# Even split of the 640 token columns over two PSUM banks in the gated branch mix (gate products, branch output products, sigmoid and mix multiply)

A Trainium2 kernel in raw Bass, reviewed for correctness before it was run.

## The reference

~~~python
import jax, jax.numpy as jnp
from jax import lax
import numpy as np
D_MODEL = 1024
BATCH = 1
SEQ = 128
DEPTH = 2
DEC_BATCH = 1
DEC_SEQ = 512
PAST_LEN = 128
GRID_W = 64
BLOCK = 128
ROPE_BASE = 10000.0
EPS = 1e-6
N_Q_HEADS = 8
N_KV_HEADS = 2
HEAD_DIM = 64
ATT_Q = N_Q_HEADS * HEAD_DIM
ATT_KV = N_KV_HEADS * HEAD_DIM
N_RET_HEADS = 4
RET_DK = 128
RET_DV = 128
RET_W = N_RET_HEADS * RET_DK
N_MLP_GROUPS = 4
MLP_W = 512
MLP_GC = MLP_W // N_MLP_GROUPS
N_BRANCH = 3
IN_COLS = ATT_Q + 2 * ATT_KV + 4 * RET_W + 2 * MLP_W + N_BRANCH * D_MODEL
N_MOD = 6
N_EXPERTS = 16
N_EXPERT_GROUPS = 4
EXPERTS_PER_GROUP = N_EXPERTS // N_EXPERT_GROUPS
TOP_K = 2
EXPERT_FF = 512
MOE_BLOCK = 128
kernel_name = 'hybrid_diffusion_prefix_trunk_step'
def rms_norm(x, g):
    xf = x.astype(jnp.float32)
    y = xf * lax.rsqrt(jnp.mean(xf * xf, axis=-1, keepdims=True) + EPS)
    return (y * g.astype(jnp.float32)).astype(x.dtype)
def axial_rope(rows, dim):
    r = jnp.repeat(jnp.arange(rows, dtype=jnp.float32), GRID_W)
    col = jnp.tile(jnp.arange(GRID_W, dtype=jnp.float32), rows)
    half = dim // 2
    inv = ROPE_BASE ** (-jnp.arange(0, half, 2, dtype=jnp.float32) / half)
    ar = r[:, None] * inv
    ac = col[:, None] * inv
    ang = jnp.concatenate([ar, ar, ac, ac], axis=-1)
    return jnp.cos(ang), jnp.sin(ang)
def apply_rope(x, cos, sin):
    x1, x2, x3, x4 = jnp.split(x, 4, axis=-1)
    rot = jnp.concatenate([-x2, x1, -x4, x3], axis=-1)
    return (x * cos[:, None, :] + rot * sin[:, None, :]).astype(x.dtype)
def modulation(cond, w, b):
    m = jnp.einsum('bd,de->be', jax.nn.silu(cond), w) + b
    return [t[:, None, :] for t in jnp.split(m, N_MOD, axis=-1)]
def block_attention(q, k, v):
    B, Sq, Hq, dh = q.shape
    Hkv = k.shape[2]
    G = Hq // Hkv
    qb = q.reshape(B, Sq // BLOCK, BLOCK, Hkv, G, dh).transpose(1, 0, 2, 3, 4, 5)
    scale = dh ** -0.5
    def one_block(qi):
        s = jnp.einsum('bqhgd,bkhd->bhgqk', qi, k, preferred_element_type=jnp.float32) * scale
        p = jax.nn.softmax(s, axis=-1).astype(v.dtype)
        return jnp.einsum('bhgqk,bkhd->bqhgd', p, v)
    o = lax.map(one_block, qb)
    return o.transpose(1, 0, 2, 3, 4, 5).reshape(B, Sq, Hq * dh)
def retention_chunked(q, k, v, log_gamma, s0):
    B, S, H, dk = q.shape
    dv = v.shape[-1]
    N = S // BLOCK
    qc = q.astype(jnp.float32).reshape(B, N, BLOCK, H, dk)
    kc = k.astype(jnp.float32).reshape(B, N, BLOCK, H, dk)
    vc = v.astype(jnp.float32).reshape(B, N, BLOCK, H, dv)
    i = jnp.arange(BLOCK, dtype=jnp.float32)
    diff = i[:, None] - i[None, :]
    dmat = jnp.exp(jnp.where(diff[None] >= 0, diff[None] * log_gamma[:, None, None], -jnp.inf))
    inner = jnp.einsum('bnihd,bnjhd->bnhij', qc, kc) * dmat[None, None]
    o_inner = jnp.einsum('bnhij,bnjhe->bnihe', inner, vc)
    k_dec = kc * jnp.exp((BLOCK - 1 - i)[:, None] * log_gamma)[None, None, :, :, None]
    kv = jnp.einsum('bnjhd,bnjhe->nbhde', k_dec, vc)
    chunk_decay = jnp.exp(BLOCK * log_gamma)[None, :, None, None]
    def step(s, kv_n):
        return chunk_decay * s + kv_n, s
    s_end, s_start = lax.scan(step, s0.astype(jnp.float32), kv)
    q_dec = qc * jnp.exp((i + 1)[:, None] * log_gamma)[None, None, :, :, None]
    o_cross = jnp.einsum('bnihd,nbhde->bnihe', q_dec, s_start)
    return (o_inner + o_cross).reshape(B, S, H, dv), s_end
def bidir_retention(q, k, v, lg_f, lg_b, s0_f, s0_b):
    o_f, s_f = retention_chunked(q, k, v, lg_f, s0_f)
    o_b, s_b = retention_chunked(q[:, ::-1], k[:, ::-1], v[:, ::-1], lg_b, s0_b)
    return o_f + o_b[:, ::-1], s_f, s_b
def head_group_norm(o, g):
    mu = jnp.mean(o, axis=-1, keepdims=True)
    var = jnp.mean(jnp.square(o - mu), axis=-1, keepdims=True)
    y = (o - mu) * lax.rsqrt(var + EPS)
    return y.reshape(o.shape[0], o.shape[1], -1) * g.astype(jnp.float32)
def chunk_mlp(u, v, w_s, b_s, g_norm):
    B, S, _ = u.shape
    vn = rms_norm(v, g_norm).reshape(B, S // BLOCK, BLOCK, N_MLP_GROUPS, MLP_GC)
    f = jnp.einsum('gij,bnjgc->bnigc', w_s, vn) + b_s.T[None, None, :, :, None]
    return u * f.reshape(B, S, MLP_W).astype(u.dtype)
def route(h, w_router, b_router):
    T = h.shape[0]
    scores = jax.nn.sigmoid(jnp.einsum('td,de->te', h, w_router, preferred_element_type=jnp.float32))
    sel = (scores + b_router.astype(jnp.float32)).reshape(T, N_EXPERT_GROUPS, EXPERTS_PER_GROUP)
    group_score = jnp.sum(lax.top_k(sel, TOP_K)[0], axis=-1)
    g_idx = jnp.argmax(group_score, axis=-1)
    in_group = jnp.take_along_axis(sel, g_idx[:, None, None], axis=1)[:, 0]
    _, loc = lax.top_k(in_group, TOP_K)
    eid = g_idx[:, None] * EXPERTS_PER_GROUP + loc
    w = jnp.take_along_axis(scores, eid, axis=-1)
    return eid, w / jnp.sum(w, axis=-1, keepdims=True)
def moe_ffn(h, eid, w, w_gate, w_up, w_down):
    T, D = h.shape
    A = T * TOP_K
    e_flat = eid.reshape(A)
    tok = jnp.arange(A, dtype=jnp.int32) // TOP_K
    order = jnp.argsort(e_flat)
    e_sorted = e_flat[order]
    counts = jnp.bincount(e_flat, length=N_EXPERTS)
    padded = (counts + MOE_BLOCK - 1) // MOE_BLOCK * MOE_BLOCK
    start = jnp.cumsum(counts) - counts
    pend = jnp.cumsum(padded)
    pstart = pend - padded
    dest = pstart[e_sorted] + jnp.arange(A) - start[e_sorted]
    n_blocks = -(-A // MOE_BLOCK) + N_EXPERTS
    P = n_blocks * MOE_BLOCK
    buf_tok = jnp.zeros((P,), jnp.int32).at[dest].set(tok[order])
    xb = h[buf_tok].reshape(n_blocks, MOE_BLOCK, D)
    block_e = jnp.minimum(jnp.searchsorted(pend, jnp.arange(n_blocks) * MOE_BLOCK, side='right'), N_EXPERTS - 1)
    def expert_block(args):
        xi, e = args
        a = jnp.einsum('cd,df->cf', xi, w_gate[e])
        b = jnp.einsum('cd,df->cf', xi, w_up[e])
        return jnp.einsum('cf,fd->cd', jax.nn.silu(a) * b, w_down[e])
    yb = lax.map(expert_block, (xb, block_e)).reshape(P, D)
    contrib = yb[dest] * w.reshape(A)[order][:, None].astype(yb.dtype)
    return jnp.zeros((T, D), h.dtype).at[tok[order]].add(contrib.astype(h.dtype))
def trunk_layer(x, mods, rope_a, rope_r, ctx, lw):
    B, S, _ = x.shape
    shift1, scale1, gate1, shift2, scale2, gate2 = mods
    h = rms_norm(x, lw['norm1']) * (1 + scale1) + shift1
    z = jnp.einsum('bsd,de->bse', h, lw['w_in'])
    sizes = (ATT_Q, ATT_KV, ATT_KV, RET_W, RET_W, RET_W, RET_W, MLP_W, MLP_W, D_MODEL, D_MODEL, D_MODEL)
    cuts = np.cumsum(sizes)[:-1].tolist()
    qa, ka, va, qr, kr, vr, gr, mu, mv, g_att, g_ret, g_mlp = jnp.split(z, cuts, axis=-1)
    qa = rms_norm(qa.reshape(B, S, N_Q_HEADS, HEAD_DIM), lw['q_norm'])
    ka = rms_norm(ka.reshape(B, S, N_KV_HEADS, HEAD_DIM), lw['k_norm'])
    va = va.reshape(B, S, N_KV_HEADS, HEAD_DIM)
    if rope_a is not None:
        qa = apply_rope(qa, *rope_a)
        ka = apply_rope(ka, *rope_a)
    if ctx is None:
        k_all, v_all = ka, va
        s0_f = jnp.zeros((B, N_RET_HEADS, RET_DK, RET_DV), jnp.float32)
        s0_b = s0_f
    else:
        k_ctx, v_ctx, s0_f, s0_b = ctx
        k_all = jnp.concatenate([ka, k_ctx.astype(ka.dtype)], axis=1)
        v_all = jnp.concatenate([va, v_ctx.astype(va.dtype)], axis=1)
    att = block_attention(qa, k_all, v_all)
    qr = qr.reshape(B, S, N_RET_HEADS, RET_DK)
    kr = kr.reshape(B, S, N_RET_HEADS, RET_DK) * (RET_DK ** -0.5)
    vr = vr.reshape(B, S, N_RET_HEADS, RET_DV)
    if rope_r is not None:
        qr = apply_rope(qr, *rope_r)
        kr = apply_rope(kr, *rope_r)
    lg_f = -jnp.exp(lw['ret_decay_fwd'].astype(jnp.float32))
    lg_b = -jnp.exp(lw['ret_decay_bwd'].astype(jnp.float32))
    o, s_f, s_b = bidir_retention(qr, kr, vr, lg_f, lg_b, s0_f, s0_b)
    ret = (head_group_norm(o, lw['ret_gn']) * jax.nn.silu(gr.astype(jnp.float32))).astype(x.dtype)
    cm = chunk_mlp(jax.nn.gelu(mu), jax.nn.gelu(mv), lw['w_spatial'], lw['b_spatial'], lw['mlp_norm'])
    mix = (jax.nn.sigmoid(g_att) * jnp.einsum('bsc,cd->bsd', att, lw['w_att_o'])
           + jax.nn.sigmoid(g_ret) * jnp.einsum('bsc,cd->bsd', ret, lw['w_ret_o'])
           + jax.nn.sigmoid(g_mlp) * jnp.einsum('bsc,cd->bsd', cm, lw['w_mlp_o']))
    x = x + gate1 * jnp.einsum('bsd,de->bse', mix, lw['w_out'])
    h2 = (rms_norm(x, lw['norm2']) * (1 + scale2) + shift2).reshape(B * S, D_MODEL)
    eid, wt = route(h2, lw['w_router'], lw['b_router'])
    y = moe_ffn(h2, eid, wt, lw['w_gate'], lw['w_up'], lw['w_down']).reshape(B, S, D_MODEL)
    x = x + gate2 * y
    return x, ka, va, s_f.astype(x.dtype), s_b.astype(x.dtype)
def setup_inputs(seed: int = 0) -> dict:
    key = jax.random.key(seed)
    ks = jax.random.split(key, 32)
    f32 = jnp.float32
    def nrm(k, shape, scale):
        return jax.random.normal(k, shape, f32) * scale
    decay_base = jnp.log(-jnp.log1p(-(2.0 ** (-5.0 - jnp.arange(N_RET_HEADS, dtype=f32)))))
    return {
        'x_prompt': nrm(ks[0], (BATCH, SEQ, D_MODEL), 1.0),
        'x_sample': nrm(ks[1], (DEC_BATCH, DEC_SEQ, D_MODEL), 1.0),
        'cache_k': nrm(ks[2], (DEC_BATCH, DEPTH, PAST_LEN, N_KV_HEADS, HEAD_DIM), 1.0),
        'cache_v': nrm(ks[3], (DEC_BATCH, DEPTH, PAST_LEN, N_KV_HEADS, HEAD_DIM), 1.0),
        'state_ret_fwd': nrm(ks[4], (DEC_BATCH, DEPTH, N_RET_HEADS, RET_DK, RET_DV), 0.5),
        'state_ret_bwd': nrm(ks[5], (DEC_BATCH, DEPTH, N_RET_HEADS, RET_DK, RET_DV), 0.5),
        'c': nrm(ks[6], (DEC_BATCH, D_MODEL), 1.0),
        'c_ctx': nrm(ks[7], (D_MODEL,), 1.0),
        'w_mod': nrm(ks[8], (DEPTH, D_MODEL, N_MOD * D_MODEL), 0.5 * D_MODEL ** -0.5),
        'b_mod': nrm(ks[9], (DEPTH, N_MOD * D_MODEL), 0.02),
        'norm1': 1.0 + nrm(ks[10], (DEPTH, D_MODEL), 0.02),
        'norm2': 1.0 + nrm(ks[11], (DEPTH, D_MODEL), 0.02),
        'w_in': nrm(ks[12], (DEPTH, D_MODEL, IN_COLS), D_MODEL ** -0.5),
        'q_norm': 1.0 + nrm(ks[13], (DEPTH, HEAD_DIM), 0.02),
        'k_norm': 1.0 + nrm(ks[14], (DEPTH, HEAD_DIM), 0.02),
        'ret_decay_fwd': decay_base[None, :] + nrm(ks[15], (DEPTH, N_RET_HEADS), 0.01),
        'ret_decay_bwd': decay_base[None, :] + nrm(ks[16], (DEPTH, N_RET_HEADS), 0.01),
        'ret_gn': 1.0 + nrm(ks[17], (DEPTH, RET_W), 0.02),
        'mlp_norm': 1.0 + nrm(ks[18], (DEPTH, MLP_W), 0.02),
        'w_spatial': nrm(ks[19], (DEPTH, N_MLP_GROUPS, BLOCK, BLOCK), BLOCK ** -0.5),
        'b_spatial': 1.0 + nrm(ks[20], (DEPTH, N_MLP_GROUPS, BLOCK), 0.02),
        'w_att_o': nrm(ks[21], (DEPTH, ATT_Q, D_MODEL), ATT_Q ** -0.5),
        'w_ret_o': nrm(ks[22], (DEPTH, RET_W, D_MODEL), RET_W ** -0.5),
        'w_mlp_o': nrm(ks[23], (DEPTH, MLP_W, D_MODEL), MLP_W ** -0.5),
        'w_out': nrm(ks[24], (DEPTH, D_MODEL, D_MODEL), D_MODEL ** -0.5),
        'w_router': nrm(ks[25], (D_MODEL, N_EXPERTS), D_MODEL ** -0.5),
        'b_router': nrm(ks[26], (N_EXPERTS,), 0.01),
        'w_gate': nrm(ks[27], (DEPTH, N_EXPERTS, D_MODEL, EXPERT_FF), D_MODEL ** -0.5),
        'w_up': nrm(ks[28], (DEPTH, N_EXPERTS, D_MODEL, EXPERT_FF), D_MODEL ** -0.5),
        'w_down': nrm(ks[29], (DEPTH, N_EXPERTS, EXPERT_FF, D_MODEL), EXPERT_FF ** -0.5),
    }
def reference(x_prompt, x_sample, cache_k, cache_v, state_ret_fwd, state_ret_bwd, c, c_ctx,
              w_mod, b_mod, norm1, norm2, w_in, q_norm, k_norm, ret_decay_fwd, ret_decay_bwd,
              ret_gn, mlp_norm, w_spatial, b_spatial, w_att_o, w_ret_o, w_mlp_o, w_out,
              w_router, b_router, w_gate, w_up, w_down):
    lws = [dict(norm1=norm1[l], norm2=norm2[l], w_in=w_in[l], q_norm=q_norm[l], k_norm=k_norm[l],
                ret_decay_fwd=ret_decay_fwd[l], ret_decay_bwd=ret_decay_bwd[l], ret_gn=ret_gn[l],
                mlp_norm=mlp_norm[l], w_spatial=w_spatial[l], b_spatial=b_spatial[l],
                w_att_o=w_att_o[l], w_ret_o=w_ret_o[l], w_mlp_o=w_mlp_o[l], w_out=w_out[l],
                w_router=w_router, b_router=b_router,
                w_gate=w_gate[l], w_up=w_up[l], w_down=w_down[l]) for l in range(DEPTH)]
    x = x_prompt
    ks, vs, sfs, sbs = [], [], [], []
    for l in range(DEPTH):
        mods = modulation(c_ctx[None, :], w_mod[l], b_mod[l])
        x, k_l, v_l, sf_l, sb_l = trunk_layer(x, mods, None, None, None, lws[l])
        ks.append(k_l)
        vs.append(v_l)
        sfs.append(sf_l)
        sbs.append(sb_l)
    y_prompt = x
    new_k = jnp.stack(ks, axis=1)
    new_v = jnp.stack(vs, axis=1)
    new_sf = jnp.stack(sfs, axis=1)
    new_sb = jnp.stack(sbs, axis=1)
    rows = x_sample.shape[1] // GRID_W
    rope_a = axial_rope(rows, HEAD_DIM)
    rope_r = axial_rope(rows, RET_DK)
    x = x_sample
    for l in range(DEPTH):
        mods = modulation(c, w_mod[l], b_mod[l])
        ctx = (cache_k[:, l], cache_v[:, l], state_ret_fwd[:, l], state_ret_bwd[:, l])
        x, _, _, _, _ = trunk_layer(x, mods, rope_a, rope_r, ctx, lws[l])
    y_sample = x
    return (y_prompt, y_sample, new_k, new_v, new_sf, new_sb)
_drawn_inputs = setup_inputs
def setup_inputs(seed=0):
    import zlib
    import numpy as np
    out = dict(_drawn_inputs(seed))
    spreads = {}
    factors = {'cache_k': 3.056,
     'cache_v': 3.471,
     'q_norm': 13.386,
     'k_norm': 7.987,
     'ret_gn': 20.941,
     'mlp_norm': 10.665,
     'b_spatial': 11.783,
     'norm2': 3.173}
    for name, (base, spread) in spreads.items():
        noise = np.random.default_rng([zlib.crc32(name.encode()), seed]).standard_normal(out[name].shape)
        drawn = base * np.exp(spread * noise) if base else spread * noise
        out[name] = __import__('jax').numpy.asarray(drawn.astype(out[name].dtype))
    for name, factor in factors.items():
        out[name] = (out[name] * factor).astype(out[name].dtype)
    return out
~~~

## The kernel before

This version passed the check below.

Parts that the change does not touch are left out, as marked.

~~~python
from contextlib import ExitStack
import numpy as np
import concourse.bass as bass
from concourse import mybir
F32 = mybir.dt.float32
U32 = mybir.dt.uint32
F32R = mybir.dt.float32r
ALU = mybir.AluOpType
ACT = mybir.ActivationFunctionType
AX = mybir.AxisListType
P = 128
D = 1024
KD = D // P
LAYERS = 2
NT = 5
NS = 4
PROMPT = NT - 1
T = NT * P
GRID_W = 64
EPS = 1e-6
HQ, HKV, DH = 8, 2, 64
HR = 4
NMOD = 6
IN_COLS = 6912
C_QR, C_MU, C_GATE = 768, 2816, 3840
NE, NG, EPG = 16, 4, 4
FF = 512
NBLK = 26
NTAB = NBLK + 2
PAIRS = NE // 2
OVER_PAIRS = (NBLK - NE) // 2
SLOT = 4096
BIG = 1.0e30
DEST, N_OVER, E_OVER = NTAB, NTAB + 2 * NT, NTAB + 2 * NT + 1
OVER = 2 * OVER_PAIRS
BLK_IDX = E_OVER + OVER
STATES = [(0, 0), (0, 1), (0, 2), (1, 3), (1, 2), (1, 1), (0, PROMPT), (1, PROMPT)]
def rope_table(dim):
    rows = NS * P // GRID_W
    r = np.repeat(np.arange(rows, dtype=np.float32), GRID_W)
    c = np.tile(np.arange(GRID_W, dtype=np.float32), rows)
# ... lines 42 to 45 left out
    sign = np.tile(np.repeat([-1.0, 1.0], dim // 4), 2)
# ... lines 47 to 62 left out
PERSISTENT, DISTANCES = shape_tables()
# ... lines 64 to 79 left out
def trunk(nc, I, O):
    with ExitStack() as ctx:
        def sem(name):
            return ctx.enter_context(nc.semaphore(name))
        def signal(name, per, before=0):
            return Signal(sem(name), per, before)
        def sb(name, cols, dt=F32):
            return ctx.enter_context(nc.sbuf_tensor(name, [P, cols], dt))
        mod_dram = nc.dram_tensor("mod_dram", (LAYERS, 2, NMOD, D), F32, kind="Internal").ap()
        x_dram = nc.dram_tensor("x_dram", (T, D), F32, kind="Internal").ap()
        h2_dram = nc.dram_tensor("h2_dram", (T, D), F32, kind="Internal").ap()
        y_dram = nc.dram_tensor("y_dram", (NBLK * P, D), F32, kind="Internal").ap()
# ... lines 92 to 105 left out
        ps = ctx.enter_context(nc.psum_tensor("ps", [P, 8, 512], F32))
# ... lines 107 to 174 left out
        MODT = 2 * NMOD
        MOD_A = 8
# ... lines 177 to 259 left out
        g_p = signal("gate_product", 24)
        g_a = signal("gate_sigmoid", 24)
        o3_p = signal("branch_product", 24)
        mix_v = signal("mix_ready", 24)
        res_in = signal("residual_in", 48)
        w_p = signal("out_product", 10)
# ... lines 266 to 323 left out
        def _(sp):
            def load(s, src, nk, cols):
                sp.dma_start(slot[s][:, 0:nk * cols].rearrange("p (k c) -> p k c", k=nk), src).then_inc(full[s], 16)
            def rows(ap):
                return ap.rearrange("(k p) c -> p k c", p=P)
# ... lines 329 to 343 left out
            def expert(l, e, half):
                for i, (nm, nk, cols) in enumerate((("w_gate", KD, FF), ("w_up", KD, FF), ("w_down", 4, D))):
                    src = I[nm][l:l + 1, bass.ds(e, 1)].rearrange("o e (k p) c -> p (o e k) c", p=P)
                    yield 3 * half + i, src, nk, cols
            def read_before(l, n, j, s):
                if s % 3 < 2:
# ... lines 350 to 353 left out
            for key in plan:
# ... lines 355 to 362 left out
                for half in range(2):
                    for s, src, nk, cols in expert(l, half, half):
                        if s < 4:
                            sp.wait_ge(*last_read(held[s]))
                        elif s == 4:
                            w(sp, h2_p, l, NT)
                            w(sp, h2_out, l, 16 * NT)
                        load(s, src, nk, cols)
                with sp.Fori(1, PAIRS) as j:
                    for half in range(2):
                        for s, src, nk, cols in expert(l, 2 * j + half, half):
                            read_before(l, half, j, s)
                            load(s, src, nk, cols)
                w(sp, y_p, l, 4 * PAIRS)
                n_over = sp.value_load(slots_u[0:1, N_OVER:N_OVER + 1], min_val=0, max_val=9)
                with sp.If(n_over > 0):
                    with sp.Fori(0, OVER_PAIRS) as j:
                        for half in range(2):
                            e = sp.value_load(slots_u[0:1, bass.ds(2 * j + (E_OVER + half), 1)],
                                              min_val=0, max_val=NE - 1)
                            for s, src, nk, cols in expert(l, e, half):
                                read_before(l, NE + half, j, s)
                                load(s, src, nk, cols)
                with sp.Else():
                    for s in range(6):
# ... lines 388 to 413 left out
        mlp_tmp = w_(13312, 512)
        mixT = w_(8192, KD * T).rearrange("p (k t) -> p k t", k=KD)
        sg = [w_(13312 + 640 * b, 640) for b in range(2)]
        mix_tmp = w_(14592, 640)
        gate1 = w_(15232, 2 * D).rearrange("p (s d) -> p s d", s=2)
        xh = hT[:, :].rearrange("p (t d) -> p t d", t=NT)
# ... lines 420 to 428 left out
        mod_batch = {0: (11264, 0), 1: (13312, 0), 2: (15360, MOD_A)}
        xb = [w_(8192 + D * b, D) for b in range(2)]
        xbT = [w_(10240 + D * b, D) for b in range(2)]
        sa = [w_(12288 + 512 * b, 512) for b in range(2)]
        hd = [w_(13312 + 512 * b, 512) for b in range(2)]
        hdT = [w_(14336 + 512 * b, 512) for b in range(2)]
        yb = [w_(15360 + D * b, D) for b in range(2)]
        y1 = [w_(11264 + 2 * D * b, D) for b in range(2)]
        y2 = [w_(11264 + 2 * D * b + D, D) for b in range(2)]
        gate2 = branch[:, 0:2 * D].rearrange("p (s d) -> p s d", s=2)
        zeros = branch[:, 8 * T:8 * T + 512]
        cond_rows = hT[0:16, 0:P]
        at[0] = 8 * T
        (r_sc, r_sel, r_mask, r_oh0, r_oh1, r_oh, r_tmp, r_masked) = (
            take(branch, NT * NE).rearrange("p (t e) -> p t e", t=NT) for _ in range(8))
        r_m1, r_n1, r_m2, r_n2 = (take(branch, NT * NG) for _ in range(4))
        r_gs = take(branch, NT * 8).rearrange("p (t e) -> p t e", t=NT)
        r_top = take(branch, NT * 8).rearrange("p (t e) -> p t e", t=NT)
        r_gi = take(branch, NT * 8).bitcast(U32).rearrange("p (t e) -> p t e", t=NT)
        r_ei = take(branch, NT * 8).bitcast(U32).rearrange("p (t e) -> p t e", t=NT)
        r_gf = take(branch, NT)
        r_ef = [take(branch, NT) for _ in range(2)]
        r_w = [take(branch, NT) for _ in range(2)]
        r_wn = [take(branch, NT) for _ in range(2)]
        r_rank = [take(branch, NT) for _ in range(2)]
        r_dest = [take(branch, NT) for _ in range(2)]
        r_hi, r_ob, r_sum, r_fl = (take(branch, NT) for _ in range(4))
        r_cnt, r_ov, r_c0, r_c1, r_ex = (take(branch, NE) for _ in range(5))
        r_le = take(branch, OVER * NE).rearrange("p (b e) -> p b e", b=OVER)
        r_eo = take(branch, OVER)
        r_mod = [take(branch, NT) for _ in range(2)]
        assert at[0] <= 12 * T, at[0]
        def flat(a):
            return a.rearrange("p a b -> p (a b)")
        def heads(a):
            return a.rearrange("p (h i) -> p h i", h=HR)
        def bank(b, n=512):
            return ps[:, b, 0:n]
        def two(b):
            return ps[:, b:b + 2, :].rearrange("p b c -> p (b c)")[:, 0:T]
        def cond_of(tt):
            return 1 if tt == PROMPT else 0
        def mod_at(batch, t, part):
            base, first = mod_batch[batch]
            c = base + (t - first) * 512
            return work[part, c:c + 512]
        def tok(tt):
            return slice(tt * P, (tt + 1) * P)
        @block.tensor
        def _(pe):
            def mm(out, lhsT, rhs, k, n):
                return pe.matmul(out, lhsT, rhs, start=(k == 0), stop=(k == n - 1))
            def mod_tile(batch, l, t):
                n = l * MODT + t
                if n >= 2:
                    pe.wait_ge(mod_ev, n - 1)
                s = slot_of["mod", l, t]
                pe.wait_ge(full[s], full_at(("mod", l, t)))
                out = ps[0:2, 4 + t % 2, :]
                for k in range(KD):
                    pe.matmul(out, scT[:, k:16:KD], slot[s][:, k * 512:(k + 1) * 512], start=(k == 0), stop=False)
                pe.matmul(out, ones[64:65, 0:2], mod_at(batch, t, slice(64, 65)), start=False,
                          stop=True).then_inc(mod_mm, 1)
            pe.wait_ge(cond_in, 16 * 3)
            pe.transpose(ps[:, 7, 0:16], cond_rows, ident[0:16, 0:16]).then_inc(cond_t, 1)
            pe.wait_ge(cond_s, 1)
            pe.wait_ge(bias_in, 16)
            for t in range(MODT):
                mod_tile(0, 0, t)
            for l in range(LAYERS):
                def loaded(name):
                    s = slot_of[l, name]
                    pe.wait_ge(full[s], full_at((l, name)))
                    return slot[s]
                if l > 0:
                    w(pe, hd_v, l - 1, NB2)
                    pe.wait_ge(bias_in, 16 * (2 * l + 1))
                    for t in range(MOD_A, MODT):
                        mod_tile(2, l, t)
                    w(pe, y_a, l - 1, 2 * NB2)
                pe.wait_ge(mod_ev, MODT * (l + 1))
# ... lines 510 to 524 left out
                def project(g, name, tt, cols):
# ... lines 526 to 528 left out
                    for k in range(KD):
                        i = mm(bank(4 + g % 4, cols), h3[:, k, tok(tt)], wt[:, k * cols:(k + 1) * cols], k, KD)
                    i.then_inc(z_p.sem, 1)
                turn_in(0)
# ... lines 533 to 545 left out
                for tt in range(NT + 1):
                    if tt >= 2:
                        w(pe, qt_a, l, tt - 1)
                    if tt < NT:
                        w(pe, qk_v, l, tt + 1)
                        for i4 in range(4):
                            pe.transpose(ps[:, tt % 2, i4 * P:(i4 + 1) * P], zq[:, tt, i4 * P:(i4 + 1) * P], ident)
                    src = zq[:, tt, 512:640] if tt < NT else kc_raw
                    pe.transpose(ps[:, 2 + tt % 2, 0:P], src, ident).then_inc(qt_p.sem, 1)
                w(pe, z_a, l, 5 * NT)
                w(pe, qt_a, l, NT + 1)
# ... lines 557 to 578 left out
                def values(u):
# ... lines 580 to 585 left out
                    for c in range(nk):
# ... lines 587 to 590 left out
                        else:
                            v = v_cache[:, kv - 640:kv - 640 + DH]
                        i = mm(ps[:, 6 + tt % 2, h * DH:(h + 1) * DH], probT[u % 2][:, c * P:(c + 1) * P], v, c, nk)
                    i.then_inc(pv_p.sem, 1)
                def turn_att(tt):
# ... lines 596 to 599 left out
                NU = NT * HQ
# ... lines 601 to 632 left out
                for tt in range(NT):
                    for src, b, sig_p, sig_e in ((0, 2, rq_p, rq_v), (1, 3, rk_p, rk_a)):
                        if tt >= 1:
                            w(pe, sig_e, l, tt)
                        for h in range(HR):
                            i = pe.transpose(ps[:, b, h * P:(h + 1) * P], zr[:, tt, src, h * P:(h + 1) * P], ident)
                        i.then_inc(sig_p.sem, 1)
                    if tt >= 1:
                        w(pe, gr_a, l, tt)
                    for k in range(KD):
                        i = mm(bank(5), h3[:, k, tok(tt)], wt[:, k * 512:(k + 1) * 512], k, KD)
                    i.then_inc(gr_p.sem, 1)
                    w(pe, rq_v, l, tt + 1)
# ... lines 646 to 654 left out
                    for h in range(HR):
                        hs = slice(h * P, (h + 1) * P)
                        n = 3 if tt < NS else 1
                        i = mm(ps[:, 6, hs], inner[tt % 2][:, h, :], zr[:, tt, 2, hs], 0, n)
                        if tt < NS:
                            mm(ps[:, 6, hs], rqTf[:, h, :], sf_st[tt][:, hs], 1, n)
                            i = mm(ps[:, 6, hs], rqTb[:, h, :], sb_st[tt][:, hs], 2, n)
                    i.then_inc(o_p.sem, 1)
                turn_ret(NT - 1)
# ... lines 664 to 666 left out
                for s, name in enumerate(("mu", "mv")):
                    wt = loaded(name)
                    for tt in range(NT):
# ... lines 670 to 672 left out
                        for k in range(KD):
                            i = mm(bank(g % 4), h3[:, k, tok(tt)], wt[:, k * 512:(k + 1) * 512], k, KD)
                        i.then_inc(m_p.sem, 1)
                w(pe, in_v, l, NT)
# ... lines 677 to 679 left out
                    w(pe, cm_v, l, tt + 1)
                    if tt >= 2:
                        w(pe, cm_a, l, tt - 1)
                    for c in range(4):
                        i = pe.transpose(ps[:, 6 + tt % 2, c * P:(c + 1) * P], cmb[tt % 2][:, c * P:(c + 1) * P], ident)
                    i.then_inc(cm_p.sem, 1)
                for tt in range(NT):
                    w(pe, vn_v, l, tt + 1)
                    if tt >= 2:
                        w(pe, cm_v, l, tt - 1)
                    for g in range(4):
                        gs = slice(g * P, (g + 1) * P)
                        i = pe.matmul(ps[:, 4 + tt % 2, gs], wsT[:, gs], gv[:, tt, gs], start=True, stop=True)
                    i.then_inc(f_p.sem, 1)
                    if tt >= 1:
                        turn_cm(tt - 1)
                turn_cm(NT - 1)
                w(pe, m_a, l, 2 * NT)
                w(pe, cm_v, l, NT)
                w(pe, cm_a, l, NT)
                w(pe, hh_v, l, 1)
                w(pe, hl_g, l, 2)
                hi3 = h_hi.rearrange("p (k t) -> p k t", k=KD)
                lo3 = h_lo.rearrange("p (k t) -> p k t", k=KD)
                for br, src in enumerate((attT, retT, cmT)):
                    wo = None
                    for c in range(KD):
                        n = 8 * br + c
                        if c == 0:
                            wo = loaded(f"o{br}")
                        b = 2 * (n % 2)
                        if n >= 2:
                            w(pe, g_a, l, n - 1)
                        gc = (c % 4) * P
                        w(pe, wg_v, l, n + 1)
                        w_lo = slot_r[slot_of[l, f"g{br}{c // 4}"]]
                        for k in range(KD):
                            wg = w_hi[n % 3][:, k * P:(k + 1) * P]
                            products = ((wg, hi3), (wg, lo3), (w_lo[:, k * 512 + gc:k * 512 + gc + P], hi3))
                            for m, (wk, hk) in enumerate(products):
                                mm(bank(b), wk, hk[:, k, 0:512], 3 * k + m, 3 * KD)
                                i = mm(bank(b + 1, P), wk, hk[:, k, 512:640], 3 * k + m, 3 * KD)
                        i.then_inc(g_p.sem, 1)
                        if n >= 2:
                            w(pe, mix_v, l, n - 1)
                        for k in range(4):
                            mm(bank(4 + b), wo[:, k * D + c * P:k * D + (c + 1) * P], src[:, k, 0:512], k, 4)
                        for k in range(4):
                            i = mm(bank(5 + b, P), wo[:, k * D + c * P:k * D + (c + 1) * P], src[:, k, 512:640], k, 4)
                        i.then_inc(o3_p.sem, 1)
                w(pe, mix_v, l, 24)
                def turn_h2(tt):
                    w(pe, h2_v, l, tt + 1)
                    if tt >= 2:
                        w(pe, h2_a, l, tt - 1)
                        w(pe, h2_q, l, tt - 1)
                    for k in range(KD):
                        i = pe.transpose(ps[:, 4 + 2 * (tt % 2) + k // 4, (k % 4) * P:(k % 4 + 1) * P],
                                         h2[:, tt, k * P:(k + 1) * P], ident)
                    i.then_inc(h2_p.sem, 1)
                for tt in range(NT):
                    for half in range(2):
                        q = 2 * tt + half
                        wt = loaded(f"out{half}")
                        if q >= 4:
                            w(pe, x_v, l, q - 3)
                        for k in range(KD):
                            i = mm(bank(q % 4), mixT[:, k, tok(tt)], wt[:, k * 512:(k + 1) * 512], k, KD)
                        i.then_inc(w_p.sem, 1)
                    if tt >= 1:
                        turn_h2(tt - 1)
                turn_h2(NT - 1)
                pe.wait_ge(const_in, 32)
                w(pe, h2_a, l, NT)
                w(pe, h2_q, l, NT)
                for tt in range(NT):
                    for k in range(KD):
                        i = mm(ps[:, 0, tt * NE:(tt + 1) * NE], h2T[:, k, tok(tt)], w_rt[:, k * NE:(k + 1) * NE], k, KD)
                i.then_inc(lo_p.sem, 1)
                def next_mods(first, last):
                    if l + 1 < LAYERS:
                        for t in range(first, last):
                            mod_tile(1, l + 1, t)
                if l + 1 < LAYERS:
                    pe.wait_ge(bias_in, 16 * (2 * l + 2))
                next_mods(0, 3)
                w(pe, oh_v, l, 1)
                for tt in range(NT):
                    out = ps[:, 1, tt * NE:(tt + 1) * NE]
                    for t2 in range(tt):
                        mm(out, ones, r_oh[:, t2, :], t2, tt + 1)
                    mm(out, before, r_oh[:, tt, :], tt, tt + 1)
                for tt in range(NT):
                    i = mm(ps[:, 1, 80:96], ones, r_oh[:, tt, :], tt, NT)
                i.then_inc(rk_p2.sem, 1)
                next_mods(3, 6)
                for n in range(2):
                    w(pe, tab_v, l, n + 1)
                    for tt in range(NT):
                        i = mm(ps[:, 2, 0:NTAB], slot_oh[n][:, tt, :], block_oh[n][:, tt, :], n * NT + tt, 2 * NT)
                i.then_inc(tk_p.sem, 1)
                next_mods(6, MOD_A)
# ... lines 782 to 791 left out
                def pair(j, n0, u0):
# ... lines 793 to 795 left out
                    def gate(b):
# ... lines 797 to 799 left out
                        for k in range(KD):
                            i = mm(bank(2 + b), xbT[b][:, k * P:(k + 1) * P], wt[:, k * 512:(k + 1) * 512], k, KD)
                        i.then_inc(a_p.sem, 1)
                    def up(b):
                        wt = got(3 * b + 1)
                        for k in range(KD):
                            i = mm(bank(4 + b), xbT[b][:, k * P:(k + 1) * P], wt[:, k * 512:(k + 1) * 512], k, KD)
                        i.then_inc(a_p.sem, 1)
                    def turn_h(b):
# ... lines 809 to 812 left out
                    def down(b):
                        pe.wait_ge(ht_v.sem, ht_v.at(l, n0 + b + 1) + 2 * j)
                        wt = got(3 * b + 2)
                        for half in range(2):
                            if half == 0:
                                pe.wait_ge(y_a.sem, y_a.at(l, 2 * (n0 + b) - 1) + 4 * j)
                            for k in range(4):
                                i = mm(bank(2 + b if half else 7), hdT[b][:, k * P:(k + 1) * P],
                                       wt[:, k * D + half * 512:k * D + half * 512 + 512], k, 4)
                            i.then_inc(y_p.sem, 1)
# ... lines 823 to 846 left out
        def _(act):
            A = act.activation
            act.dma_start(const[:, :], I["persistent"]).then_inc(cond_in, 16)
            for n, nm in enumerate(("c", "c_ctx")):
                src = I[nm].rearrange("o (k p) -> (o k) p", p=P) if nm == "c" else I[nm].rearrange("(k p) -> k p", p=P)
                act.dma_start(cond_rows[KD * n:KD * n + KD, :], src).then_inc(cond_in, 16)
            act.sem_inc(y_a.sem, y_a.before)
            for b in range(2):
# ... lines 855 to 877 left out
            for l in range(LAYERS):
# ... lines 879 to 929 left out
                def exp_unit(u):
                    n = 640 if u // HQ < NS else P
                    w(act, mx_v, l, u + 1)
                    A(prob[u % 2][:, 0:n], two(2 * (u % 2))[:, 0:n], ACT.Exp, bias=negmax[:, u:u + 1],
                      accum_out=psums[:, u:u + 1]).then_inc(e_a.sem, 1)
                def take_att(tt):
                    w(act, at_p, l, tt + 1)
                    A(attT[:, :, tok(tt)], heads(bank(6 + tt % 2)), ACT.Copy).then_inc(at_a.sem, 1)
                NU = NT * HQ
                exp_unit(0)
                for u in range(NU):
                    if u + 1 < NU:
                        exp_unit(u + 1)
                    w(act, pt_p, l, u + 1)
                    n = 640 if u // HQ < NS else P
                    A(probT[u % 2][:, 0:n], two(4)[:, 0:n], ACT.Copy).then_inc(pt_a.sem, 1)
                    if u >= 12 and (u - 12) % HQ == 0:
                        take_att((u - 12) // HQ)
                take_att(NT - 1)
                A(sf_st[0], s_raw[:, 0:512], ACT.Copy).then_inc(st_a.sem, 1)
                A(sb_st[NS - 1], s_raw[:, 512:1024], ACT.Copy).then_inc(st_a.sem, 1)
                def take_ret(tt):
                    w(act, rt_p, l, tt + 1)
                    A(retT[:, :, tok(tt)], heads(bank(7)), ACT.Copy).then_inc(rt_ev.sem, 1)
                for tt in range(NT):
                    w(act, rk_p, l, tt + 1)
                    if tt >= 1:
                        w(act, in_p, l, tt)
                    A(flat(rkT), bank(3), ACT.Copy).then_inc(rk_a.sem, 1)
                    w(act, gr_p, l, tt + 1)
                    if tt >= 1:
                        w(act, rn_v, l, tt)
                    A(sgr, bank(5), ACT.Silu).then_inc(gr_a.sem, 1)
                    if tt >= 1:
                        take_ret(tt - 1)
                    root(l, bna[:, 0:4])
                take_ret(NT - 1)
                w(act, st_out, l, 32)
                for g in range(2 * NT):
                    w(act, m_p, l, g + 1)
                    A((gu if g < NT else gv)[:, g % NT, :], bank(g % 4), ACT.Gelu_apprx_tanh).then_inc(m_a.sem, 1)
                root(l, st[:, 0:NT])
                act.wait_ge(y_zero, 32)
                for tt in range(NT):
                    w(act, cm_p, l, tt + 1)
                    A(cmT[:, :, tok(tt)], heads(bank(6 + tt % 2)), ACT.Copy).then_inc(cm_a.sem, 1)
                for n in range(24):
                    w(act, g_p, l, n + 1)
                    if n >= 2:
                        w(act, mix_v, l, n - 1)
                    A(sg[n % 2], two(2 * (n % 2)), ACT.Sigmoid).then_inc(g_a.sem, 1)
                def take_h2(tt):
                    w(act, h2_p, l, tt + 1)
                    A(h2T[:, 0:4, tok(tt)], heads(bank(4 + 2 * (tt % 2))), ACT.Copy).then_inc(h2_a.sem, 1)
                for tt in range(NT):
                    w(act, x_v, l, 2 * tt + 2)
                    if tt >= 1:
                        w(act, ssq2, l, tt)
                    A(sq2, xh[:, tt, :], ACT.Square, accum_out=st[:, tt:tt + 1]).then_inc(ssq2.sem, 1)
                    root(l, st[:, tt:tt + 1])
                    if tt >= 1:
                        take_h2(tt - 1)
                take_h2(NT - 1)
                w(act, lo_p, l, 1)
                A(flat(r_sc), bank(0, NT * NE), ACT.Sigmoid).then_inc(sc_a.sem, 1)
                if l + 1 < LAYERS:
                    for t in range(MOD_A):
                        take_mod(1, l + 1, t)
                w(act, tk_v, l, 1)
                def pair(j, n0):
                    def take_x(b, n):
                        act.wait_ge(xt_p.sem, xt_p.at(l, n + 1) + 2 * j)
                        A(xbT[b], ps[:, 0:2, :].rearrange("p b c -> p (b c)"), ACT.Copy).then_inc(xt_a.sem, 1)
                    def gate(b):
                        act.wait_ge(a_p.sem, a_p.at(l, 2 * (n0 + b) + 1) + 4 * j)
                        A(sa[b], bank(2 + b), ACT.Silu).then_inc(si_a.sem, 1)
                    def store(b):
                        act.wait_ge(y_out[b].sem, y_out[b].at(l, 16 * (n0 // 2)) + 16 * j)
                        for half in range(2):
                            act.wait_ge(y_p.sem, y_p.at(l, 2 * (n0 + b) + half + 1) + 4 * j)
                            A(yb[b][:, half * 512:half * 512 + 512], bank(2 + b if half else 7),
                              ACT.Copy).then_inc(y_a.sem, 1)
                        act.wait_ge(y_a.sem, y_a.at(l, 2 * (n0 + b) + 2) + 4 * j)
                        act.dma_start(y_dram[bass.ds((2 * j + (n0 + b)) * P, P), :], yb[b]).then_inc(y_out[b].sem, 16)
                    gate(0)
                    take_x(1, n0 + 1)
                    gate(1)
                    store(0)
                    take_x(0, n0 + 2)
                    store(1)
                w(act, xt_p, l, 1)
# ... lines 1021 to 1055 left out
        def _(dve):
            V = dve
            TT, TS, STT = V.tensor_tensor, V.tensor_scalar, V.scalar_tensor_tensor
# ... lines 1059 to 1073 left out
            for l in range(LAYERS):
# ... lines 1075 to 1097 left out
                for tt in range(NT):
# ... lines 1099 to 1112 left out
                    def quarter(ap, b, n):
                        return ap.rearrange("p (h a b n) -> p h a b n", a=2, b=2, n=n)[:, :, :, b, :]
                    def rope(src, tmp, table, dim):
                        nh = src.shape[1] // dim
                        for b in range(2):
                            sin = quarter(table[:, tt, 1, :], b, dim // 4).broadcast_to([P, nh, 2, dim // 4])
                            step.mark(TT(out=quarter(tmp, b, dim // 4), in0=quarter(src, 1 - b, dim // 4), in1=sin,
                                         op=ALU.mult))
                        step.settle()
                        hh = src.rearrange("p (h d) -> p h d", d=dim)
                        step.do(TT(out=hh, in0=hh, in1=table[:, tt, 0, :].unsqueeze(1).broadcast_to([P, nh, dim]),
                                   op=ALU.mult))
                        return TT(out=src, in0=src, in1=tmp, op=ALU.add)
                    rope(zq[:, tt, 0:640], qk_tmp, rope_a, DH).then_inc(qk_v.sem, 1)
                    w(V, qk_v, l, tt + 1)
# ... lines 1128 to 1146 left out
                for u in range(NT * HQ):
                    w(V, s_p, l, u + 1)
                    n = 640 if u // HQ < NS else P
                    V.tensor_reduce(negmax[:, u:u + 1], two(2 * (u % 2))[:, 0:n], AX.X, ALU.max,
                                    negate=True).then_inc(mx_v.sem, 1)
                    if u >= 9 and (u - 9) % HQ == 0:
# ... lines 1153 to 1186 left out
                        step.mark(TS(out=o_tmp[:, hs], in0=bank(6)[:, hs], scalar1=mean_var[:, 2 * h:2 * h + 1],
                                     scalar2=bna[:, 4 + h:5 + h], op0=ALU.subtract, op1=ALU.mult))
                    step.settle()
                    step.do(TT(out=o_tmp, in0=o_tmp, in1=ret_gain, op=ALU.mult))
                    w(V, gr_a, l, tt + 1)
                    TT(out=o_tmp, in0=o_tmp, in1=sgr, op=ALU.mult).then_inc(rn_v.sem, 1)
                V.tensor_copy(h_hi, hT[:, :]).then_inc(hh_v.sem, 1)
                def split_gate(n):
                    br, c = divmod(n, KD)
                    name = f"g{br}{c // 4}"
                    V.wait_ge(full[slot_of[l, name]], full_at((l, name)))
                    if n >= 3:
                        w(V, g_p, l, n - 2)
                    raw, rest = (m[slot_of[l, name]].rearrange("p (k c) -> p k c", k=KD)[:, :, (c % 4) * P:(c % 4 + 1) * P]
                                 for m in (slot, slot_r))
                    high = w_hi[n % 3].rearrange("p (k c) -> p k c", k=KD)
                    step.do(V.tensor_copy(high, raw))
                    TT(out=rest, in0=raw, in1=high.bitcast(F32), op=ALU.subtract).then_inc(wg_v.sem, 1)
                w(V, st_out, l, 32)
                for n in range(3):
                    split_gate(n)
                for tt in range(NT):
                    w(V, m_a, l, NT + tt + 1)
                    step.do(V.tensor_tensor_reduce(mlp_tmp, gv[:, tt, :], gv[:, tt, :], 1.0, 0.0, ALU.mult, ALU.add,
                                                   st[:, tt:tt + 1]))
                inverse_root(st[:, 0:NT], st2[:, 0:NT], 1.0 / 512)
                for tt in range(NT):
                    STT(out=gv[:, tt, :], in0=gv[:, tt, :], scalar=st2[:, tt:tt + 1], in1=mlp_gain, op0=ALU.mult,
                        op1=ALU.mult).then_inc(vn_v.sem, 1)
                for tt in range(NT):
                    w(V, f_p, l, tt + 1)
                    for g in range(4):
                        gs = slice(g * P, (g + 1) * P)
                        i = STT(out=cmb[tt % 2][:, gs], in0=bank(4 + tt % 2)[:, gs], scalar=bs[:, g:g + 1],
                                in1=gu[:, tt, gs], op0=ALU.add, op1=ALU.mult)
                    i.then_inc(cm_v.sem, 1)
                for n in range(24):
                    c = n % KD
                    w(V, g_a, l, n + 1)
                    w(V, o3_p, l, n + 1)
                    prod = two(4 + 2 * (n % 2))
                    if n < KD:
                        TT(out=mixT[:, c, :], in0=sg[n % 2], in1=prod, op=ALU.mult).then_inc(mix_v.sem, 1)
                    else:
                        w(V, mix_v, l, n)
                        step.do(TT(out=mix_tmp, in0=sg[n % 2], in1=prod, op=ALU.mult))
                        TT(out=mixT[:, c, :], in0=mixT[:, c, :], in1=mix_tmp, op=ALU.add).then_inc(mix_v.sem, 1)
                    if n + 3 < 24:
                        split_gate(n + 3)
                def gain_of(cond):
                    step.do(STT(out=gain2[cond], in0=gain2[cond], scalar=1.0, in1=norm2_row, op0=ALU.add,
                                op1=ALU.mult))
                def residual(tt):
                    for half in range(2):
                        cs = slice(half * 512, half * 512 + 512)
                        q = 2 * tt + half
                        w(V, w_p, l, q + 1)
                        if q >= 1:
                            w(V, x_v, l, q)
                        step.do(TT(out=out_tmp, in0=bank(q % 4), in1=gate1[:, cond_of(tt), cs], op=ALU.mult))
                        TT(out=xh[:, tt, cs], in0=xh[:, tt, cs], in1=out_tmp, op=ALU.add).then_inc(x_v.sem, 1)
                def norm_mid(tt):
                    cond = cond_of(tt)
                    w(V, ssq2, l, tt + 1)
                    inverse_root(st[:, tt:tt + 1], st2[:, tt:tt + 1], 1.0 / D)
                    step.do(STT(out=h2[:, tt, :], in0=xh[:, tt, :], scalar=st2[:, tt:tt + 1], in1=gain2[cond],
                                op0=ALU.mult, op1=ALU.mult))
                    TT(out=h2[:, tt, :], in0=h2[:, tt, :], in1=shift2[cond], op=ALU.add).then_inc(h2_v.sem, 1)
                def take_h2(tt):
                    w(V, h2_p, l, tt + 1)
                    V.tensor_copy(h2T[:, 4:8, tok(tt)], heads(bank(5 + 2 * (tt % 2)))).then_inc(h2_q.sem, 1)
                w(V, mod2_in, l, 48)
                gain_of(0)
                w(V, res_in, l, 48)
                for tt in range(NT):
                    residual(tt)
                    if tt == PROMPT:
                        w(V, mod2p_in, l, 32)
                        gain_of(1)
                    norm_mid(tt)
                    if tt >= 1:
                        take_h2(tt - 1)
                take_h2(NT - 1)
                def tiles_of(ap):
                    return ap.unsqueeze(1).broadcast_to([P, NT, NE])
                def per_tile(ap):
# ... lines 1273 to 1319 left out
                step.do(V.tensor_copy(r_c0, r_ov))
                src, dst = r_c0, r_c1
                for sft in (1, 2, 4, 8):
                    step.mark(V.tensor_copy(dst[:, 0:sft], src[:, 0:sft]))
                    step.do(TT(out=dst[:, sft:NE], in0=src[:, sft:NE], in1=src[:, 0:NE - sft], op=ALU.add))
                    src, dst = dst, src
                run = src
                step.do(TT(out=r_ex, in0=run, in1=r_ov, op=ALU.subtract))
                step.do(TS(out=r_ex, in0=r_ex, scalar1=float(NE - 1), scalar2=None, op0=ALU.add))
# ... lines 1329 to 1397 left out
        def _(pool):
            G = pool
# ... lines 1400 to 1570 left out
_INS = ["x_prompt", "x_sample", "cache_k", "cache_v", "state_ret_fwd", "state_ret_bwd", "c", "c_ctx", "w_mod", "b_mod",
# ... lines 1572 to 1574 left out
_OUTS = [("y_prompt", (1, P, D)), ("y_sample", (1, NS * P, D)), ("new_k", (1, LAYERS, P, HKV, DH)),
         ("new_v", (1, LAYERS, P, HKV, DH)), ("new_sf", (1, LAYERS, HR, P, P)), ("new_sb", (1, LAYERS, HR, P, P))]
def kernel(**inputs):
# ... lines 1578 to 1588 left out
    for key, a in arrays.items():
        ins[key[3:-5]] = nc.dram_tensor(key, a.shape, _mybir.dt.from_np(a.dtype), kind="ExternalInput").ap()
    for i, (name, shape) in enumerate(_OUTS):
        outs[name] = nc.dram_tensor(f"out_{i}_dram", shape, _mybir.dt.float32, kind="ExternalOutput").ap()
# ... lines 1593 to 1596 left out
~~~

## The change

In the branch-mix phase each gate product and each branch output product covers 640 token columns, held in a pair of PSUM banks as 512 + 128. The change divides them evenly, 320 columns in each bank, so that no matmul in the phase is left with a short 128-column moving operand. Two helpers express the layout: `halves(b)` views the bank pair as [P, 2, 320], and `in_halves(a)` views a contiguous 640-column SBUF row in the same shape. The sigmoid and the mix multiplies use these views, so `sg`, `mix_tmp` and `mixT` keep their plain token order.

~~~diff
--- before.py
+++ after.py
@@ -465,8 +465,12 @@
         def bank(b, n=512):
             return ps[:, b, 0:n]
         def two(b):
             return ps[:, b:b + 2, :].rearrange("p b c -> p (b c)")[:, 0:T]
+        def halves(b):
+            return ps[:, b:b + 2, 0:T // 2]
+        def in_halves(a):
+            return a.rearrange("p (s c) -> p s c", s=2)
         def cond_of(tt):
             return 1 if tt == PROMPT else 0
         def mod_at(batch, t, part):
             base, first = mod_batch[batch]
@@ -716,17 +720,18 @@
                         for k in range(KD):
                             wg = w_hi[n % 3][:, k * P:(k + 1) * P]
                             products = ((wg, hi3), (wg, lo3), (w_lo[:, k * 512 + gc:k * 512 + gc + P], hi3))
                             for m, (wk, hk) in enumerate(products):
-                                mm(bank(b), wk, hk[:, k, 0:512], 3 * k + m, 3 * KD)
-                                i = mm(bank(b + 1, P), wk, hk[:, k, 512:640], 3 * k + m, 3 * KD)
+                                for half in range(2):
+                                    i = mm(bank(b + half, T // 2), wk, hk[:, k, half * T // 2:(half + 1) * T // 2],
+                                           3 * k + m, 3 * KD)
                         i.then_inc(g_p.sem, 1)
                         if n >= 2:
                             w(pe, mix_v, l, n - 1)
-                        for k in range(4):
-                            mm(bank(4 + b), wo[:, k * D + c * P:k * D + (c + 1) * P], src[:, k, 0:512], k, 4)
-                        for k in range(4):
-                            i = mm(bank(5 + b, P), wo[:, k * D + c * P:k * D + (c + 1) * P], src[:, k, 512:640], k, 4)
+                        for half in range(2):
+                            for k in range(4):
+                                i = mm(bank(4 + b + half, T // 2), wo[:, k * D + c * P:k * D + (c + 1) * P],
+                                       src[:, k, half * T // 2:(half + 1) * T // 2], k, 4)
                         i.then_inc(o3_p.sem, 1)
                 w(pe, mix_v, l, 24)
                 def turn_h2(tt):
                     w(pe, h2_v, l, tt + 1)
@@ -976,9 +981,9 @@
                 for n in range(24):
                     w(act, g_p, l, n + 1)
                     if n >= 2:
                         w(act, mix_v, l, n - 1)
-                    A(sg[n % 2], two(2 * (n % 2)), ACT.Sigmoid).then_inc(g_a.sem, 1)
+                    A(in_halves(sg[n % 2]), halves(2 * (n % 2)), ACT.Sigmoid).then_inc(g_a.sem, 1)
                 def take_h2(tt):
                     w(act, h2_p, l, tt + 1)
                     A(h2T[:, 0:4, tok(tt)], heads(bank(4 + 2 * (tt % 2))), ACT.Copy).then_inc(h2_a.sem, 1)
                 for tt in range(NT):
@@ -1223,14 +1228,14 @@
                 for n in range(24):
                     c = n % KD
                     w(V, g_a, l, n + 1)
                     w(V, o3_p, l, n + 1)
-                    prod = two(4 + 2 * (n % 2))
+                    prod = halves(4 + 2 * (n % 2))
                     if n < KD:
-                        TT(out=mixT[:, c, :], in0=sg[n % 2], in1=prod, op=ALU.mult).then_inc(mix_v.sem, 1)
+                        TT(out=in_halves(mixT[:, c, :]), in0=in_halves(sg[n % 2]), in1=prod, op=ALU.mult).then_inc(mix_v.sem, 1)
                     else:
                         w(V, mix_v, l, n)
-                        step.do(TT(out=mix_tmp, in0=sg[n % 2], in1=prod, op=ALU.mult))
+                        step.do(TT(out=in_halves(mix_tmp), in0=in_halves(sg[n % 2]), in1=prod, op=ALU.mult))
                         TT(out=mixT[:, c, :], in0=mixT[:, c, :], in1=mix_tmp, op=ALU.add).then_inc(mix_v.sem, 1)
                     if n + 3 < 24:
                         split_gate(n + 3)
                 def gain_of(cond):
~~~

## The check

The check is the build for the chip, then a run in the instruction-level simulator with its race detector on. The run must end, and the outputs must be finite and agree with the reference within bounds. The ways it can end:

A. it passes
B. a data race: two accesses to the same memory (SBUF, PSUM or DRAM) that nothing orders, a PSUM bank conflict among them
C. a semaphore race: a wait that different increments can meet, or an increment or clear that is not ordered with a wait and can change what the wait sees
D. deadlock or hang: instructions wait on each other for ever, whether the build finds the cycle, the simulator stops, or the run times out
E. NaN or inf turns up in an output or on the way
F. wrong values: finite, but they differ from the reference by more than the check allows
G. a read of memory that was never written or still holds another tile's data, or an access out of bounds
H. the build refuses the kernel: no space, an operand or instruction that the hardware rules do not allow, or a check of the builder such as low-precision accumulation
I. the chip stops the program with an error

## The review, before the run

The main risk is a producer and a consumer disagreeing on the new PSUM layout. A missed reader would take 512 contiguous columns from the first bank, including 192 columns this phase did not write.

**Writers.** `half * T // 2` parses as `(half * T) // 2`, giving 0 and 320, with ends at 320 and 640. Gate half 0 goes to `bank(b, 320)` and half 1 to `bank(b + 1, 320)`. The output products use 4+b and 5+b in the same way. Each output is 1280 bytes, inside one 2 KiB bank. The token slices cover 0..639 once.

**Readers.** The gate banks are read only by the sigmoid, now `halves(2 * (n % 2))`. The product banks are read only through `prod = halves(4 + 2 * (n % 2))`, which feeds both the `n < KD` multiply and the `mix_tmp` multiply. All three sites changed. `two` remains in `exp_unit`, the `negmax` reduce and the `probT` copy, which belong to attention, whose shown readers are untouched. `halves` reads columns 0..319 of each bank, exactly what was written, so there is no unwritten read.

**SBUF order.** `in_halves` splits a unit-stride row into (2, 320), so element (s, c) is token 320s + c. That matches the bank holding it. The second multiply-add, `in0=mixT[:, c, :], in1=mix_tmp`, stays flat over the same bytes. Footprints are unchanged: `sg` at 13312..14591, `mix_tmp` at 14592..15231, `mixT` at 8192..13311.

**Accumulation.** A gate has 8 k × 3 products, so each bank receives 24 matmuls with index `3 * k + m` from 0 to 23. Start falls at 0 and stop at 23 in both banks. The two interleaved groups lie in different banks. The Trainium skill's PSUM page says a first matmul clears written-bits only in its own bank and quadrants, so neither start disturbs the other group. The output products run four matmuls per half, start at k = 0.

**Semaphores.** `i` is still the last matmul issued: half 1, k = 7, m = 2 for the gate, and half 1, k = 3 for the output product. There is one `g_p` and one `o3_p` increment per n, 24 per layer, matching `signal(..., 24)`. Matmuls complete in program order, so one increment covers both banks. `g_a` and `mix_v` still rise once per n.

**Bank reuse within the loop.** Gate n reuses the banks of n−2 after `w(pe, g_a, l, n - 1)`, so sigmoid n−2 is finished. The output product waits `w(pe, mix_v, l, n - 1)`, so multiply n−2 is finished. `sg[n % 2]` is rewritten only after ACT's own `mix_v` wait.

**Newly written columns.** Columns 128..319 of the odd banks are new to this phase. Before it, the PE waits for `m_a` 2·NT (banks 0–3 drained by Gelu), `cm_v` NT (banks 4 and 5 drained by DVE) and `cm_a` NT (banks 6 and 7 drained by ACT). Those readers use whole banks, so the waits cover the extra columns. After the phase, `w(pe, mix_v, l, 24)` protects every later use.

**Operands.** Three-dimensional ACT and DVE operands already occur, as in `heads(bank(...))`, and spanning two banks in one read was already done by `two`. Each multiply has one PSUM input. Rearranging an integer-indexed slice already occurs in `rope`. Shapes are [128, 2, 320] on every side. The high/low `hk` operands are the same tensors, sliced at 320 instead of 512.

**Numerics.** Each output element sums the same terms in the same k and product order.

**Python scope.** `half` is a local loop variable, and `down` has its own. The helpers sit beside `two` and are visible in every engine block.

The least trusted place is the DVE multiply that mixes a rearranged `mixT[:, c, :]` output with a strided two-bank PSUM input. Its shapes and order close by the arithmetic above.

Chances: A 95%, B 1%, C 0.5%, D 0.5%, E 0.5%, F 1%, G 0.5%, H 1%, I 0%.

Forecast: A.

## The result

The version passed the check.

## Which parts matter

Each of these was run through the same check:

- the change without its part at lines 980 to 980 (from `A(sg[n % 2], two(2 * (n % 2)), ACT.Sigmoid).then_inc(g_a.sem, 1)`) of the kernel before: gave wrong values ("output 0 (1, 128, 1024): relative error 9.071e-01 (under 2e-2 is asked for); farthest at (0, 5, 474): 13.17385482788086 for -22.11812973022461 / output 1 (1, 512, 1024): relative error 5.753e-01 (under 2e-2 is asked for); farthest at (0, 384, 536): -21.171857833862305 for 12.953903198242188 / output 2 (1, 2, 128, 2, 64): relative error 4.820e-01 (under 2e-2 is asked for); farthest at (0, 1, 80, 0, 6): 23.548046112060547 for -5.913573265075684")
- the change without its part at lines 1227 to 1232 (from `prod = two(4 + 2 * (n % 2))`) of the kernel before: gave wrong values ("output 0 (1, 128, 1024): relative error 1.366e+00 (under 2e-2 is asked for); farthest at (0, 119, 474): 43.3587760925293 for -10.406170845031738 / output 1 (1, 512, 1024): relative error 1.138e+00 (under 2e-2 is asked for); farthest at (0, 488, 26): -43.913814544677734 for 26.845046997070312 / output 2 (1, 2, 128, 2, 64): relative error 9.090e-01 (under 2e-2 is asked for); farthest at (0, 1, 111, 0, 26): -18.998571395874023 for 24.552518844604492")

## Why

The change moves the boundary between the two banks of a pair from token 512 to token 320. It holds because the writers and all three readers moved together, and because the existing waits already covered whole banks.

**Layout, the riskiest place.** The PE writes `bank(b + half, T // 2)` from `hk[:, k, half * T // 2:(half + 1) * T // 2]`. Tokens 0..319 land in columns 0..319 of the first bank, and tokens 320..639 land in columns 0..319 of the second. `halves(b)` reads `ps[:, b:b + 2, 0:T // 2]`, which is exactly those columns. `in_halves` maps element (s, c) of a contiguous row to token 320s + c, so `sg`, `mix_tmp` and `mixT` stay in token order. The flat `in0=mixT[:, c, :], in1=mix_tmp` therefore needs no change.

**What a forgotten reader does.** Two runs decide this.
- With the old sigmoid line, `two(2 * (n % 2))` takes columns 0..511 of the first bank and 0..127 of the second. Gate positions 320..511 then come from columns the phase did not write, and positions 512..639, the prompt tile, get the gates of tokens 320..447. The run gave wrong values, with relative errors of 9.071e-01, 5.753e-01 and 4.820e-01 on outputs 0, 1 and 2.
- With the old product lines, the same shift hits the branch products, with errors of 1.366e+00, 1.138e+00 and 9.090e-01.

The farthest points in the sample output, tokens 384 and 488, both lie in 320..511. Later steps mix tokens, so that fits the account but does not prove it.

Both runs gave finite numbers rather than an unwritten read. The code explains this: Gelu inputs had filled 512 columns of banks 0–3 through `bank(g % 4)`. The four `gs` slices had filled banks 4 and 5, and the `cmb` transposes had filled banks 6 and 7.

**Accumulation.** Each gate bank gets 24 matmuls with index `3 * k + m`, 0 to 23, so each bank has its own start and stop. Each product bank gets four. The interleaved groups sit in different banks. Had the index been counted across the halves, the second bank would have had no start and could have added to old sums (not run).

**Signals.** `i` is the last matmul issued, half 1 in both loops, and there is one `g_p` and one `o3_p` increment per n, 24 per layer. Taking `i` from half 0 of the output products would let DVE start before the second bank was done (not run).

**Bank reuse.** The odd banks now use columns 128..319 as well.
- On entry, `w(pe, m_a, l, 2 * NT)`, `w(pe, cm_v, l, NT)` and `w(pe, cm_a, l, NT)` cover the last readers of all eight banks.
- Inside the loop, `w(pe, g_a, l, n - 1)` and `w(pe, mix_v, l, n - 1)` hold trip n until the readers of trip n−2 are done.
- On exit, `w(pe, mix_v, l, 24)` covers the pairs, since DVE waits for `g_a` and `o3_p` before each multiply.

The passing run, with the race detector on, agrees.

**Not settled.** No run shows the kernel without the PE part or with one of these waits removed. No timing is shown, so whether the even split is faster is open. The definition of `step.do` is among the lines left out; its ordering of `mix_tmp` before the add is taken from its use and from the pass.

## On a chip

The pass does not show speed, or the error of the high/low product scheme on silicon. The new two-bank pattern has support: the Trainium skill's page "SBUF — State Buffer" reports that float32 PSUM accesses by VectorE and ScalarE copies with a later step of one 2 KiB row were measured on trn2 to reach the next bank of the same partition. The two-tensor multiply was not among the instructions measured. Nothing shown is a chip run of this kernel.

## The review in hindsight

The forecast was right. The deciding step was to treat the change as a layout contract and list every reader: "All three sites changed." The two runs with a part left out confirm that this risk was real, since forgetting the sigmoid alone, or the two multiplies together, ruins the result. Working out that columns 128..319 of the odd banks are new to the phase, and checking the entry waits against them, closed the other real question.

One small gap: the review said a missed reader would take "192 columns this phase did not write" but did not carry on to what those columns hold. The 512-column writes of the earlier phases to the same banks show that they hold finite leftovers, so such a slip gives wrong values and not a refused read. The forecast did not depend on it.

The place named as least trusted, the DVE multiply with a rearranged `mixT` output, was sound, and it was in a part whose omission broke the kernel.

## What to carry to other kernels

When a PSUM layout changes, list every reader of those banks and map a few element numbers from writer to reader; leaving one engine's reads on the old view gave relative errors of about 0.5 to 1.4 on the three outputs reported here. Do not count on an unwritten-memory check to catch it, because banks that an earlier phase filled can hold plausible finite values. When the footprint in a bank grows, check the waits before and after the phase against the whole bank and not only the new columns, and check that each bank has its own first matmul of its accumulation group.
